# A change to a kernel

A Trainium2 kernel in raw Bass. Each change is traced through the code before it is run; then its result is given, and at the end why.

## The inputs

From the reference program:

~~~python
D_MODEL = 1024
BATCH = 1
SEQ = 256
DEPTH = 2
N_MIXERS = 4
D_FF = 2816
MEM_LEN = 256
X_HEADS = 4
X_HEAD_DIM = 128
X_WIDTH = X_HEADS * X_HEAD_DIM
POOL_WINDOWS = (2, 4, 8, 16)
POOL_GROUPS = len(POOL_WINDOWS)
POOL_GROUP_DIM = D_MODEL // POOL_GROUPS
DIFF_HEAD_DIM = 64
DIFF_HEADS = D_MODEL // (2 * DIFF_HEAD_DIM)
DIFF_QK = DIFF_HEADS * 2 * DIFF_HEAD_DIM
DIFF_V = DIFF_HEADS * 2 * DIFF_HEAD_DIM
Q_BLOCK = 128
MLSTM_HEADS = 4
MLSTM_HEAD_DIM = D_MODEL // MLSTM_HEADS
MLSTM_CONV = 4
MLSTM_CHUNK = 64
GLA_HEADS = 4
GLA_KEY_DIM = D_MODEL // 2 // GLA_HEADS
GLA_VALUE_DIM = D_MODEL // GLA_HEADS
GLA_GATE_RANK = 16
GLA_TAU = 16.0
GLA_CHUNK = 64
NORM_EPS = 1e-6
SUBLN_EPS = 1e-5
POOL_IN = D_MODEL + X_WIDTH
DIFF_IN = 2 * DIFF_QK + DIFF_V + X_WIDTH
MLSTM_IN = 4 * D_MODEL + 2 * MLSTM_HEADS + X_WIDTH
GLA_IN = 2 * GLA_HEADS * GLA_KEY_DIM + 2 * D_MODEL + GLA_GATE_RANK + X_WIDTH
MIX_OUT = D_MODEL + X_WIDTH
DEPTH_2 = 1
N_MEM = 256
NEG_INF = -1e30
def setup_inputs(seed=0):
    out = dict(first_inputs(seed))
    for name, value in second_inputs(seed + 1).items():
        if name != "x":
            out[name + "_2"] = value
    return out
def setup_inputs(seed=0):
    import zlib
    import numpy as np
    out = dict(_drawn_inputs(seed))
    spreads = {}
    factors = {'mem_norm_g': 5.274, 'diff_norm_g': 3.784}
    for name, (base, spread) in spreads.items():
        noise = np.random.default_rng([zlib.crc32(name.encode()), seed]).standard_normal(out[name].shape)
        drawn = base * np.exp(spread * noise) if base else spread * noise
        out[name] = __import__('jax').numpy.asarray(drawn.astype(out[name].dtype))
    for name, factor in factors.items():
        out[name] = (out[name] * factor).astype(out[name].dtype)
    return out
~~~

## The kernel

This version passes the check below. Parts that the changes do not touch are left out, as marked.

~~~python
import math
from contextlib import ExitStack
import numpy as np
import concourse.bass as bass
from concourse import mybir
F32 = mybir.dt.float32
F32R = mybir.dt.float32r
ALU = mybir.AluOpType
ACT = mybir.ActivationFunctionType
AX = mybir.AxisListType
P = 128
D = 1024
S = 256
KT = D // P
D_FF = 2816
MID_TILES = D_FF // P
CHUNK = 2048
POOL_WINDOWS = (2, 4, 8, 16)
RAW = 3
RING = 3
# ... lines 21 to 27 stand in the diff
FULL = ((0, 256), (256, 256))
GAINS = ["norm_g00", "norm_g01", "norm_g02", "norm_g10", "norm_g11", "norm_g12", "mem_norm_g",
         "pool_scale", "final_norm_g", "g_pre_mix", "g_post_mix", "g_pre_cross", "g_mem",
# ... lines 31 to 43 left out
def tables():
    t = np.zeros((P, N_TABLES), np.float32)
    def put(name, a):
        at, width = TABLES[name]
# ... lines 48 to 56 left out
    for name, rot, inv in (
            ("moba", 16, 500000.0 ** (-np.arange(8) * 2.0 / 16)),
            ("ret", 64, 1.0 / 10000.0 ** np.linspace(0.0, 1.0, 32))):
        half = rot // 2
# ... lines 61 to 76 left out
    for h in range(4):
        lg = np.log(1.0 - 2.0 ** (-5.0 - h))
        d = np.arange(S)[None, :] - p[:, None]
        d = np.where(d >= 0, np.exp(lg * np.maximum(d, 0)), 0.0) * 64 ** -0.5
# ... lines 81 to 86 stand in the diff
        self.chunks = []
        self.bank_reader = []
        self.c = self.e = self.read = self.m = self.y = self.j = self.u = self.aux = 0
# ... lines 90 to 102 left out
        self.late_steps = set()
        self.acts_users = 0
        self.mem_users = 0
# ... lines 106 to 111 stand in the diff
        return k
    def chunk(self, kind, source, amid=None, **k):
        self.chunks.append(source)
        item = dict(k, kind=kind, c=self.c, opened=amid is not None)
        if amid:
            self.add("open", chunk=item)
            amid()
        self.items.append(item)
        self.c += 1
        return item
# ... lines 122 to 143 left out
        for half in range(2):
# ... lines 145 to 155 left out
    def prep(self, gain, resid, last_down=None, double=False, wait=False):
        it = self.add("prep", gain=gain, resid=resid, first=self.acts, acts_free=self.acts_users,
                      x_new=self.x_new, y=self.y, y_chunk=self.y_chunk, x_turned=self.x_turned, n=self.stat,
                      double=double, wait=wait)
# ... lines 160 to 181 left out
    def down(self, source_name, idx, pairs, mid=None):
        for n, (pair, tiles) in enumerate(pairs):
# ... lines 184 to 186 left out
            self.last_down = self.chunk(
                "down", (source_name, idx, "rows", pair), None if last else mid, tiles=tiles, first=(n == 0),
                last=last, mixed=max(self.tile_at[t] for t in tiles), j=self.acc_j, acc_taken=self.acc_taken,
                turn=None)
        self.y += 3
        self.y_chunk = self.c
    def up(self, source, p):
# ... lines 194 to 202 stand in the diff
            self.bank_reader.append(("mid_done", 2 * (self.m + p) + t + 1))
        self.e += 2
    def bank_free(self, n):
        return [self.bank_reader[e - 2] if e >= 2 else None for e in range(self.e, self.e + n)]
    def to_read(self, n):
        for _ in range(n):
            self.read += 1
            self.bank_reader.append(("prod_read", self.read))
# ... lines 211 to 217 stand in the diff
            item["turn_mid"] = self.add("turn_mid", m=m + 1, aux=self.aux)
            self.aux += 1
# ... lines 220 to 232 stand in the diff
    def project(self, source, col, dest, at, of="x", mid=None, factors=None):
        self.chunk("cols", (*source, "cols", col), mid, dest=dest, at=at, of=of, e=self.e, factors=factors,
                   acts=self.acts if of == "x" else self.mem, free=self.bank_free(1))
        self.used(of)
        self.to_read(1)
    def project_tokens(self, source, col, dest, at, of="x", mid=None, between=None):
        for k_half in range(2):
            self.chunk("rows_half", (*source, "half", (k_half, col)), mid, e=self.e, k_half=k_half, dest=dest, at=at,
                       of=of, acts=self.acts if of == "x" else self.mem, free=self.bank_free(2))
            self.used(of)
            if between and k_half == 0:
# ... lines 244 to 250 left out
    def ticks(self, groups):
        todo = [[(unit, comp) for unit in group for comp in range(unit["comps"])] for group in groups]
        first, first_u, rest = self.j, self.u, 0
        slot_free, shown = set(), set()
        weighed, to_turn, to_show, put_out = [], [], [], []
        while todo or weighed or to_turn or to_show or put_out:
# ... lines 257 to 264 left out
            to_weigh, turned = [], None
# ... lines 266 to 346 left out
def mem_units(heads, dims, q, layer=0):
    tiles = dims // P
# ... lines 349 to 387 left out
def make_plan():
# ... lines 389 to 400 left out
    def downs(slot, name, idx, pairs, between=None):
# ... lines 402 to 405 left out
    tiles = [MEM_TILE + kt for kt in range(KT)]
# ... lines 407 to 447 left out
    down = pl.down("pool_w_out", 0, pairs_of(4, 5, 0, 1, 2, 3))
# ... lines 449 to 464 left out
    heads = [unit_of(h, comps=2, shape=CAUSAL, table="alibi", scale=2.0 ** -(h + 1), q=("q", h), k=("k", h),
                     rows=None, v=("v", h * P), out="norm") for h in range(HEADS)]
# ... lines 467 to 513 left out
    moba = [unit_of(h, shape=CAUSAL, table="mask", scale=64 ** -0.5, q=("q", h // 2), k=("k", h // 2),
                    rows=(64 * (h % 2), 64 * (h % 2) + 64), v=("v", 64 * h), v_width=64, out="mix",
                    tile=4 + h // 2, out_row=64 * (h % 2), half=h // 2 % 2, closes=h % 2 == 1) for h in range(8)]
    ret = [unit_of(h, shape=CAUSAL, table="decay", scale=1.0, q=("k", 4 + h // 2), k=("k", 6 + h // 2),
                   rows=(64 * (h % 2), 64 * (h % 2) + 64), v=("v", 512 + h * P), out="norm") for h in range(4)]
# ... lines 519 to 522 left out
    def roped_slot(dest, at, which, read, units=()):
# ... lines 524 to 593 left out
def tokens_first(a):
    return np.ascontiguousarray(np.asarray(a)[0].reshape(2, P, D).transpose(1, 0, 2))
def lay_out_chunk(inputs, source, out):
    name, idx, how, at = source
    w = inputs[name][idx]
    if how == "gate_up":
        pair, k_half = at
        v = w.reshape(KT, P, 2, D_FF)[4 * k_half:4 * k_half + 4, :, :, 2 * P * pair:2 * P * (pair + 1)]
        out.reshape(P, 4, 2, 2 * P)[...] = v.transpose(1, 0, 2, 3)
    elif how == "half":
        k_half, col = at
        v = w.reshape(2, 4, P, -1)[k_half][:, :, col:col + 512]
        out.reshape(P, 4, 512)[...] = v.transpose(1, 0, 2)
# ... lines 607 to 612 stand in the diff
    else:
        out.reshape(P, 8, COLS)[...] = w.reshape(8, P, COLS).transpose(1, 0, 2)
def build(nc, A, plan):
    items = plan.items
    N = plan.c
    assert len(plan.chunks) == N
    with ExitStack() as ctx:
        def sb(name, shape, dt=F32):
            return ctx.enter_context(nc.sbuf_tensor(name, shape, dt))
        def sem(name):
            return ctx.enter_context(nc.semaphore(name))
        raw = sb("raw", [P, RAW, CHUNK])
# ... lines 625 to 629 left out
        mix_h = sb("mix_h", [P, 12, S], F32R)
        mix_l = sb("mix_l", [P, 12, S], F32R)
# ... lines 632 to 636 left out
        four = sb("four", [P, 4, 512])
# ... lines 638 to 665 left out
        rotated = sq[:, 4:6, :]
        unread = [sq[:, 2 * b:2 * b + 2, :].rearrange("p a b -> p (a b)") for b in range(4)]
        p_slots = [four[:, 0, :], four[:, 1, :], sq[:, 6:8, :].rearrange("p a b -> p (a b)")]
# ... lines 669 to 674 stand in the diff
        minus_half = stats[:, 16:18]
        rstd = {"x": stats[:, 8:10], "mem": stats[:, 10:12], "one": stats[:, 12:14], "y": stats[:, 14:16]}
        rb_of = {"x": rb[:, 0], "mem": rb[:, 1]}
# ... lines 678 to 697 left out
        raw_loaded = [sem(f"raw_loaded{n}") for n in range(RAW)]
        vecs_loaded = sem("vecs_loaded")
        piece_loaded = [[sem(f"piece_loaded{c}{k}") for k in range(4)] for c in range(RAW)]
# ... lines 701 to 712 left out
        lo_done = sem("lo_done")
        chunk_used = sem("chunk_used")
        half_done = sem("half_done")
        group_done = sem("group_done")
# ... lines 717 to 722 stand in the diff
        x_new = sem("x_new")
        x_turned = sem("x_turned")
        early_hi = sem("early_hi")
        early_lo = sem("early_lo")
# ... lines 727 to 743 left out
        turned = sem("turned")
# ... lines 745 to 768 left out
        def output_at(unit):
            if unit["out_tiles"] == 2 or unit["half"] == 0:
# ... lines 771 to 773 left out
            return (prod[it["e"] % 2], prod[(it["e"] + 1) % 2], aux[:].rearrange("p (a b) -> p a b", a=2), o_bank)[g]
        def reader(engine, told):
            if told:
# ... lines 777 to 788 stand in the diff
        @block.sync
        def _(sp):
            weights = A["weights"]
            sp.dma_start(vecs[:], A["vecs"]).then_inc(vecs_loaded, 16)
            for c in range(2):
                for k in range(4):
                    if k % 2 == 0:
                        kt = 4 * c + k
                        sp.dma_start(q_t[:, kt:kt + 2], A["x_t"][:, kt:kt + 2]).then_inc(xt_loaded[kt // 2], 16)
                    sp.dma_start(raw[:, c, quarter(k)], weights[c][:, quarter(k)]).then_inc(piece_loaded[c][k], 16)
            for k in range(4):
# ... lines 800 to 814 stand in the diff
                sp.wait_ge(x_new, first + n + 1)
                sp.dma_start(A["out"][:, t, cols], x[:, t, cols]).then_inc(stored, 16)
            sp.wait_ge(stored, 64)
        @block.gpsimd
        def _(pool):
            pool.memset(mem_v[:, 0, 0:512], 0.0).then_inc(ready, 1)
            state = {"own": 0}
            def own(ins):
                ins.then_inc(pool_step, 1)
                state["own"] += 1
                pool.wait_ge(pool_step, state["own"])
            def statistic(it):
# ... lines 827 to 830 left out
                else:
                    pool.wait_ge(squared, plan.squares[n])
                own(pool.tensor_tensor(ms[:, t], ss[n % 2][:, t, 0], ss[n % 2][:, t, 1], ALU.add))
                if it["of"] == "xf":
                    own(pool.tensor_tensor(ms, ms, rstd["one"], ALU.mult))
                    own(pool.tensor_tensor(ms, ms, rstd["one"], ALU.mult))
                own(pool.tensor_scalar(root[:, t], ms[:, t], 1.0 / D, 1e-6, ALU.mult, ALU.add))
                if it["of"] == "xf":
                    own(pool.tensor_tensor(root, root, minus_half, ALU.pow))
                    pool.tensor_tensor(r, root, rstd["one"], ALU.mult).then_inc(rstd_done, 1)
                else:
                    pool.tensor_tensor(r[:, t], root[:, t], minus_half[:, t], ALU.pow).then_inc(rstd_done, 1)
            own(pool.memset(minus_half, -0.5))
            next_row = None
            for it in items:
# ... lines 846 to 852 stand in the diff
                        next_row = None
                    if it["n"] == 0:
                        pool.wait_ge(chunk_used, 1)
                        pool.dma_start(tabs[:, FIRST_TABLES:], A["tabs"][:, FIRST_TABLES:]).then_inc(late_tabs_loaded, 16)
                        pool.dma_start(lamb, A["lambda"]).then_inc(lam_loaded, 16)
# ... lines 858 to 863 stand in the diff
                    pool.dma_start(obuf[:], A["mem2_t"]).then_inc(mem_loaded, 16)
                elif kind == "head_sum":
                    h, n = it["head"] % 4, it["n"]
                    pool.wait_ge(hn_squared, n + 1)
                    if it["which"] == "diff":
                        own(pool.tensor_scalar(hn_ms[:, h], hn_ss[:, h], 1.0 / P, 0.0, ALU.mult, ALU.add))
                        own(pool.tensor_tensor(hn_ms[:, h], hn_ms[:, h], hn_eps[:, h], ALU.add))
                    else:
                        own(pool.tensor_scalar(hn_ms[:, h], hn_ss[:, h], 1.0 / P, 1e-6, ALU.mult, ALU.add))
                    pool.tensor_tensor(hn_r[:, h], hn_ms[:, h], minus_half, ALU.pow).then_inc(hn_rooted, 1)
                elif kind == "second_squares":
                    next_row = (xf_done, 4, 1)
                elif kind == "post_sums" and it["row"] < 3:
                    next_row = (y_copied, it["y_copied"] + 4, it["row"] + 1)
        @block.tensor
        def _(pe):
            seen = {"x": 0, "mem": 0, "mem2": 0}
            pending = []
            def piece_ready(c, k):
                if k < 3:
                    pe.wait_ge(piece_lo, 3 * c + k + 1)
                else:
                    pe.wait_ge(lo_done, c + 1)
# ... lines 887 to 917 left out
            def turn_pending():
                while pending:
                    it, half = pending.pop(0)
# ... lines 921 to 924 left out
            def turn_mid(it):
                pe.wait_ge(mid_done, 2 * it["m"] + 2)
# ... lines 927 to 948 left out
            def tokens_chunk(it, parts):
                of = it["of"]
                lo_done_of, hi, lo, base = operand(of)
                slot, k_half = it["c"] % RING, it["k_half"]
# ... lines 953 to 982 left out
                    for i, tile in enumerate(it["tiles"]):
                        mm = token_passes(acc[b], slot, i * D + 512 * (b // 2), mix_h[:, tile, tokens(t)],
                                          mix_l[:, tile, tokens(t)], it["first"] and i == 0, it["last"] and i == 1)
# ... lines 986 to 1016 left out
            def chunk(it, parts):
                if 0 in parts:
                    if it["c"] >= RAW:
                        pe.wait_ge(lo_done, it["c"] + 1)
                    for told in it["late_readers"]:
                        reader(pe, told)
                    if it["kind"] == "down":
                        if "mid" in it:
                            pe.wait_ge(mid_lo, it["mid"] + 1)
                        else:
                            pe.wait_ge(mixed, it["mixed"])
                        if it["first"]:
                            free_accumulators(it)
                if it["kind"] == "cols":
                    columns_chunk(it, parts)
                elif it["kind"] == "group":
                    group_chunk(it)
                elif it["kind"] == "down":
                    down_chunk(it, parts)
                else:
                    tokens_chunk(it, parts)
# ... lines 1038 to 1061 left out
                            for n in range(unit["tiles"]):
                                mm = pe.matmul(bank[:, at:at + width], dests[q][r0:r1, qt + n, t * P:(t + 1) * P],
                                               dests[k][r0:r1, kt + n, 0:width], start=(n == 0),
                                               stop=(n == unit["tiles"] - 1))
# ... lines 1066 to 1197 left out
        def _(act):
            state = {"split": 0, "target": RING}
            def split(c):
                act.wait_ge(raw_loaded[c % RAW], 16 * (c // RAW))
                if c >= RING:
                    act.wait_ge(chunk_used, c - RING + 1)
                act.copy(w_hi[:, c % RING], raw[:, c % RAW]).then_inc(hi_done, 1)
# ... lines 1205 to 1221 left out
            def split_piece(c, k):
                act.wait_ge(piece_loaded[c][k], 16)
                act.copy(w_hi[:, c, quarter(k)], raw[:, c, quarter(k)]).then_inc(hi_done if k == 3 else piece_hi, 1)
# ... lines 1225 to 1227 left out
            for it in items:
# ... lines 1229 to 1231 left out
                elif kind in ("up", "cols", "rows_half", "down", "group"):
                    flush()
                    if kind == "rows_half" and it["k_half"] and it["dest"] == "rg":
                        act.wait_ge(rstd_done, it["stat"])
                        for t in range(2):
                            if t:
                                act.wait_ge(chunk_used, it["c"] + 1)
                            else:
                                act.wait_ge(half_done, it["half"])
# ... lines 1241 to 1246 stand in the diff
                                act.wait_ge(chunk_used, it["c"] + 1)
                            else:
                                act.wait_ge(half_done, it["half"])
                            m = it["m"]
                            if m:
                                act.wait_ge(mid_done, 2 * m + t - 1)
                            act.activation(gate_s[:, t], up_bank(it, t)[:, 0:S], ACT.Silu,
                                           scale=rstd["x"][:, t:t + 1]).then_inc(silu_done, 1)
                    elif kind == "group":
                        for g in range(4):
# ... lines 1257 to 1260 left out
                            for half in range(2):
                                act.activation(mix_h[:, 2 * g + half], group_bank(it, g)[:, half], ACT.Copy,
                                               scale=gain_col("pool_scale", 2 * g + half)).then_inc(mix_hi, 1)
# ... lines 1264 to 1270 stand in the diff
                    for kt in range(KT):
                        act.wait_ge(xt_loaded[kt // 2], 16)
                        act.activation(acts_h[:, kt], q_t[:, kt], ACT.Copy, scale=gain_col(it["gain"], kt)
# ... lines 1274 to 1277 left out
                    state["split"] = RAW
                    act.wait_ge(x_loaded, 16)
                    for b in range(4):
                        t, cols = piece(b)
                        ins = square(x[:, t, cols], b, 0)
                    ins.then_inc(squared, 1)
                elif kind == "prep":
                    flush(state["target"] - 1)
                    act.wait_ge(chunk_used, it["acts_free"])
                    act.wait_ge(acts_lo, it["first"])
# ... lines 1288 to 1293 left out
                    for b in (2, 3):
                        act.wait_ge(x_new, it["x_new"] + b + 1)
                        t, cols = piece(b)
                        ins = square(x[:, t, cols], b, it["n"])
                        if b == 2 and it["resid"] != "post":
                            flush()
                    ins.then_inc(squared, 1)
                    acts_pair(it, 2)
                    acts_pair(it, 3)
                elif kind == "second_squares":
                    for b in range(4):
                        act.wait_ge(xf_done, b + 1)
                        t, cols = piece(b)
                        ins = square(x[:, t, cols], b, it["n"])
                    ins.then_inc(squared, 1)
# ... lines 1309 to 1319 left out
                elif kind == "prep_halves":
                    flush(state["target"] - 1)
                    act.wait_ge(chunk_used, it["acts_free"])
                    act.wait_ge(acts_lo, it["first"])
                    for t in range(2):
# ... lines 1325 to 1330 left out
                        for b in (t, t + 2):
                            ins = square(x[:, t, piece(b)[1]], b, it["n"])
                    ins.then_inc(squared, 1)
                elif kind == "mem_squares":
                    act.wait_ge(mem_tok_loaded, 16 * (it["which"] + 1))
                    for b in range(4):
                        t, cols = piece(b)
                        ins = square(mem_tok[:, t, cols], b, it["n"])
                    ins.then_inc(squared, 1)
                elif kind == "mem_prep":
                    act.wait_ge(mem_loaded, 16 if it["source"] == "mem" else 32)
# ... lines 1342 to 1344 left out
                        act.activation(mix_h[:, tile], mem_sources[it["source"]][:, kt], ACT.Copy,
                                       scale=gain_col(it["gain"], kt)).then_inc(mem_hi, 1)
                elif kind == "spread":
                    act.wait_ge(aux_done, it["aux"] + 1)
                    act.copy(rb_of[it["slot"]], aux[:, 0:S]).then_inc(rb_done, 1)
                elif kind == "tick":
                    if it["T"]:
                        unit, j = it["T"]
                        act.wait_ge(turned, unit["t"])
                        n = 2 * S if unit["shape"] is FULL else S + P
                        act.copy(pt_slots[unit["u"] % 2][:, 0:n], turned_at(unit)[:, 0:n]).then_inc(turned_read, 1)
                    for unit, comp, j in it["S"]:
# ... lines 1357 to 1361 left out
                        for t, (at, width) in enumerate(unit["shape"]):
                            ins = act.activation(p_slots[j % 3][:, at:at + width], src[:, at:at + width], ACT.Exp,
                                                 bias=small[:, j % 3, t:t + 1], scale=1.0 if full else -1.0,
                                                 accum_out=small[:, j % 3, 4 + t:5 + t])
                        ins.then_inc(exp_done, 1)
# ... lines 1367 to 1372 left out
                elif kind == "pool_split":
                    act.wait_ge(chunk_used, it["acts_free"])
                    act.wait_ge(acts_lo, it["first"])
                    for kt in it["kts"]:
                        act.wait_ge(pooled, 4 - kt // 2)
                        act.copy(acts_h[:, kt], pooled_u[:, kt]).then_inc(acts_hi, 1)
                elif kind == "head_sum":
# ... lines 1380 to 1383 left out
                    for t in range(2):
                        ins = act.activation(hn_unread[:, h % 2, t], output_at(it["unit"])[:, tokens(t)], ACT.Square,
                                             accum_out=hn_ss[:, h % 4, t:t + 1])
                    ins.then_inc(hn_squared, 1)
                elif kind == "head_turn":
# ... lines 1389 to 1393 left out
                    else:
                        act.copy(out, aux[:]).then_inc(mix_hi, 1)
# ... lines 1396 to 1399 left out
        def _(dve):
            state = {"split": 0, "target": RING, "own": 0}
            def split(c):
                dve.wait_ge(hi_done, c + 1)
                dve.tensor_tensor(w_lo[:, c % RING], raw[:, c % RAW], w_hi[:, c % RING].bitcast(F32),
                                  ALU.subtract).then_inc(lo_done, 1)
            def split_piece(c, k):
# ... lines 1407 to 1410 left out
                dve.tensor_tensor(w_lo[:, c, quarter(k)], raw[:, c, quarter(k)], w_hi[:, c, quarter(k)].bitcast(F32),
                                  ALU.subtract).then_inc(lo_done if k == 3 else piece_lo, 1)
# ... lines 1413 to 1417 left out
            def own(ins):
                ins.then_inc(dve_step, 1)
                state["own"] += 1
                dve.wait_ge(dve_step, state["own"])
            def lo_pair(it, bank):
                dve.wait_ge(acts_hi, it["first"] + 2 * bank + 2)
                for i in range(2):
                    kt = 2 * bank + i
                    dve.scalar_tensor_tensor(out=acts_l[:, kt], in0=acc[bank][:, i * S:(i + 1) * S],
                                             scalar=gain_col(it["gain"], kt), in1=acts_h[:, kt].bitcast(F32),
                                             op0=ALU.mult, op1=ALU.subtract).then_inc(acts_lo, 1)
            def add_piece(it, b):
                t, cols = piece(b)
                if it["resid"] == "post":
                    dve.scalar_tensor_tensor(out=x[:, t, cols], in0=ybuf[:, t, cols], scalar=rstd["y"][:, t:t + 1],
                                             in1=x[:, t, cols], op0=ALU.mult, op1=ALU.add).then_inc(x_new, 1)
# ... lines 1434 to 1438 left out
                dve.scalar_tensor_tensor(out=x[:, t, cols], in0=acc[b], scalar=it["resid"], in1=x[:, t, cols],
                                         op0=ALU.mult, op1=ALU.add).then_inc(x_new, 1)
            def scaled_output(it, n):
# ... lines 1442 to 1444 left out
                dve.tensor_tensor(ybuf[:, t, cols], acc[b], grow[:, cols], ALU.mult).then_inc(y_copied, 1)
            def add_half(it, t):
                dve.wait_ge(rstd_done, it["n"] - 1 + t)
                dve.wait_ge(y_copied, it["y_copied"] + 2 * t + 2)
                for b in (t, t + 2):
                    cols = piece(b)[1]
# ... lines 1451 to 1459 stand in the diff
                                             op1=ALU.subtract).then_inc(lo_done_of, 1)
            def weights(unit, comp, j):
                p = p_slots[j % 3]
                if unit["table"] == "decay":
                    dve.wait_ge(score_done, unit["scored"][comp])
                    reader(dve, unit["slot_free"])
                    dve.tensor_tensor(p[:, 0:S + P], score_at(j)[:, 0:S + P],
                                      table("decay")[:, unit["head"] * 384:(unit["head"] + 1) * 384],
                                      ALU.mult).then_inc(decayed, 1)
                elif unit["out"] != "norm":
                    dve.wait_ge(exp_done, unit["max_n"][comp])
                    own(dve.reciprocal(small[:, j % 3, 6:8], small[:, j % 3, 4:6]))
                    for t, (at, width) in enumerate(unit["shape"]):
                        ins = dve.tensor_scalar(p[:, at:at + width], p[:, at:at + width], small[:, j % 3, 6 + t:7 + t],
                                                None, ALU.mult)
                    ins.then_inc(weights_done, 1)
                elif comp:
                    dve.wait_ge(exp_done, unit["max_n"][comp])
                    first, second = small[:, (j - 1) % 3, 4:6], small[:, j % 3, 4:6]
# ... lines 1479 to 1484 left out
                    for t, (at, width) in enumerate(unit["shape"]):
                        ins = dve.scalar_tensor_tensor(
                            out=p[:, at:at + width], in0=p[:, at:at + width], scalar=small[:, j % 3, 2 + t:3 + t],
                            in1=p_slots[(j - 1) % 3][:, at:at + width], op0=ALU.mult, op1=ALU.add)
                    ins.then_inc(weights_done, 1)
            def tick(it):
                for unit, comp, j in it["F"]:
                    weights(unit, comp, j)
                for unit in it["L"]:
                    dve.wait_ge(o_hi, unit["o_hi"])
                    for n in range(unit["out_tiles"]):
                        dve.tensor_tensor(mix_l[:, unit["tile"] + n], output_at(unit)[:, n * S:(n + 1) * S],
                                          mix_h[:, unit["tile"] + n].bitcast(F32), ALU.subtract).then_inc(mixed, 1)
                for unit, comp, j in it["S"]:
# ... lines 1499 to 1505 left out
                    else:
                        for t, (at, width) in enumerate(unit["shape"]):
                            ins = dve.tensor_tensor_reduce(
# ... lines 1509 to 1511 left out
                        ins.then_inc(max_done, 1)
            dve.wait_ge(vecs_loaded, 16)
            own(dve.tensor_tensor(both_g[:], vecs[:, GAIN["final_norm_g"]:GAIN["final_norm_g"] + KT],
                                  vecs[:, GAIN["g_pre_mix"]:GAIN["g_pre_mix"] + KT], ALU.mult))
            for it in items:
# ... lines 1517 to 1519 left out
                elif kind in ("up", "cols", "rows_half", "down", "group"):
                    flush(state["target"] - 1 if kind == "down" and it["turn"] else None)
# ... lines 1522 to 1536 stand in the diff
                            if t:
                                dve.wait_ge(chunk_used, c + 1)
                            else:
                                dve.wait_ge(half_done, it["half"])
                            dve.tensor_scalar(tok_dests[it["dest"]][:, t, it["at"]:it["at"] + 512],
                                              prod_flat[(it["e"] + t) % 2],
                                              rstd["x" if it["of"] == "x" else "mem"][:, t:t + 1], None,
                                              ALU.mult).then_inc(prod_read, 1)
                    elif kind == "cols":
# ... lines 1546 to 1552 left out
                        if not factors:
                            dve.tensor_tensor(out, prod[it["e"] % 2], bcast(r, 2), ALU.mult).then_inc(prod_read, 1)
                        elif factors[0] == factors[1]:
                            dve.scalar_tensor_tensor(out=out, in0=prod[it["e"] % 2], scalar=factors[0], in1=bcast(r, 2),
                                                     op0=ALU.mult, op1=ALU.mult).then_inc(prod_read, 1)
                        else:
                            for n in range(2):
                                ins = dve.scalar_tensor_tensor(out=out[:, n], in0=prod[it["e"] % 2][:, n],
                                                               scalar=factors[n], in1=r, op0=ALU.mult, op1=ALU.mult)
                            ins.then_inc(prod_read, 1)
                    elif kind == "group":
                        for g in range(4):
                            for half in range(2):
                                tile = 2 * g + half
                                dve.wait_ge(mix_hi, it["mix_hi"] + 2 * g + 2)
                                dve.scalar_tensor_tensor(
                                    out=mix_l[:, tile], in0=group_bank(it, g)[:, half],
                                    scalar=gain_col("pool_scale", tile), in1=mix_h[:, tile].bitcast(F32),
                                    op0=ALU.mult, op1=ALU.subtract).then_inc(mixed, 1)
# ... lines 1572 to 1578 stand in the diff
                                      ALU.subtract).then_inc(mid_lo, 1)
                elif kind == "first_prep":
                    for kt in range(KT):
                        dve.wait_ge(acts_hi, kt + 1)
                        dve.scalar_tensor_tensor(out=acts_l[:, kt], in0=q_t[:, kt], scalar=gain_col(it["gain"], kt),
                                                 in1=acts_h[:, kt].bitcast(F32), op0=ALU.mult, op1=ALU.subtract
# ... lines 1585 to 1588 left out
                    state["split"] = RAW
# ... lines 1590 to 1605 left out
                elif kind == "second_squares":
                    dve.wait_ge(gain_row_loaded, 16)
                    dve.wait_ge(x_turned, it["x_turned"])
                    for b in range(4):
                        t, cols = piece(b)
                        dve.tensor_tensor(x[:, t, cols], x[:, t, cols], grow[:, cols], ALU.mult).then_inc(xf_done, 1)
# ... lines 1612 to 1625 left out
                elif kind == "post_sums":
                    dve.wait_ge(gain_row_loaded, 16 * (it["row"] + 1))
                    for b in range(4):
                        t, cols = piece(b)
                        dve.wait_ge(y_squared, it["y_copied"] + b + 1)
                        dve.tensor_tensor(ybuf[:, t, cols], acc[b], grow[:, cols], ALU.mult).then_inc(y_copied, 1)
                    dve.wait_ge(y_copied, it["y_copied"] + 4)
                elif kind == "mem_prep":
                    for n, (kt, tile) in enumerate(zip(it["kts"], it["tiles"])):
                        dve.wait_ge(mem_hi, it["first"] + n + 1)
                        dve.scalar_tensor_tensor(out=mix_l[:, tile], in0=mem_sources[it["source"]][:, kt],
                                                 scalar=gain_col(it["gain"], kt), in1=mix_h[:, tile].bitcast(F32),
                                                 op0=ALU.mult, op1=ALU.subtract).then_inc(mem_lo, 1)
                elif kind == "scale_x":
                    dve.wait_ge(xf_done, 4)
                    dve.wait_ge(rstd_done, it["stat"])
                    for t in range(2):
                        ins = dve.tensor_scalar(x[:, t], x[:, t], rstd["one"][:, t:t + 1], None, ALU.mult)
# ... lines 1644 to 1701 left out
                elif kind == "head_scale":
# ... lines 1703 to 1709 left out
                    else:
                        dve.wait_ge(gated, 2)
                        for t in range(2):
                            ins = dve.scalar_tensor_tensor(out=hn_on[:, h % 2, t], in0=src[:, t],
# ... lines 1714 to 1716 left out
                elif kind == "head_lo":
# ... lines 1718 to 1721 left out
                    if it["which"] == "diff":
                        dve.scalar_tensor_tensor(out=out, in0=aux[:], scalar=lam[:, 9:10], in1=hi, op0=ALU.mult,
                                                 op1=ALU.subtract).then_inc(mixed, 1)
                    else:
                        dve.tensor_tensor(out, aux[:], hi, ALU.subtract).then_inc(mixed, 1)
def number(plan):
    plan.score_reader, plan.squares = {}, {}
# ... lines 1729 to 1736 left out
    mid_aux = {}
    spreads = [it for it in plan.items if it["kind"] == "spread"]
    for it in plan.items:
        kind = it["kind"]
# ... lines 1741 to 1824 left out
        elif kind == "down":
            it["t"] = n["acc_turned"]
            it["acc3_reader"] = o_reader[1]
        if kind in ("up", "rows_half"):
            if it["k_half"]:
                n["half"] += 1
# ... lines 1831 to 1838 stand in the diff
        if kind in ("cols", "rows_half", "group", "up"):
            it["late_readers"], late_readers = late_readers, []
    assert n["mixed"] == plan.mixed
def kernel(**inputs):
# ... lines 1843 to 1845 left out
    plan = make_plan()
    number(plan)
    weights = np.empty((plan.c, P, CHUNK), np.float32)
    for n, source in enumerate(plan.chunks):
# ... lines 1850 to 1852 left out
    gains.update(mem_norm_g=inputs["mem_norm_g"], pool_scale=inputs["pool_scale"][0],
                 final_norm_g=inputs["final_norm_g"])
# ... lines 1855 to 1858 left out
    rows = np.stack([gains[name] for name in ("final_norm_g", "g_post_mix", "g_post_cross", "g_post_ffn")])
    rows = np.ascontiguousarray(np.broadcast_to(rows[:, None, :], (4, P, D)))
# ... lines 1861 to 1866 left out
    A = {k: nc.dram_tensor(f"in_{k}_dram", a.shape, F32, kind="ExternalInput").ap() for k, a in arrays.items()}
    A["out"] = nc.dram_tensor("out_dram", (P, 2, D), F32, kind="ExternalOutput").ap()
# ... lines 1869 to 1872 left out
~~~

## The check

Each version is built for the chip and then run in the instruction-level simulator with its race detector on. The run must end, and the outputs must be finite and agree with the reference within bounds. A version can fail by a data race, a semaphore race, a deadlock, NaN or inf, wrong values, a read of memory that it has not written, or a refusal by the build. The simulator fills memory that was never written with NaN and refuses most reads of bytes that still belong to an earlier tile.

## Change 1, to the kernel above

~~~diff
--- before.py
+++ after.py
@@ -21,7 +21,6 @@
 COLS = CHUNK // KT
 PAIRS = MID_TILES // 2
 MEM_TILE = 0
-MID_TILE = 8
 LAM_INIT = 0.8 - 0.6 * math.exp(-0.3 * 1)
 HEADS = 8
 CAUSAL = ((0, 128), (128, 256))
@@ -81,6 +80,10 @@
         decay += [d, d[:, 0:P]]
     put("decay", np.concatenate(decay, 1))
     return t
+def by_blocks(m):
+    return m >= PAIRS and m % PAIRS < PAIRS - 1
+def mid_tile(m):
+    return 8 + 2 * (m % 2) if m < PAIRS else 6 + 2 * (m % 3)
 class Plan:
     def __init__(self):
         self.items = []
@@ -106,6 +109,7 @@
         self.mem = 0
         self.hn = 0
         self.early_half = False
+        self.moves, self.move_behind = {}, {}
     def add(self, kind, **k):
         k["kind"] = kind
         self.items.append(k)
@@ -194,9 +198,12 @@
         for k_half in range(2):
             self.chunk("up", (*source, "gate_up", (p, k_half)), k_half=k_half, e=self.e, m=self.m + p, of="x",
                        acts=self.acts, free=self.bank_free(2), early_half=self.early_half)
-            if k_half == 0 and p:
+            if k_half == 0 and p and not by_blocks(self.m + p - 1):
                 self.add("turn_mid", m=self.m + p - 1, aux=self.aux)
                 self.aux += 1
+        if by_blocks(self.m + p):
+            self.moves[self.m + p] = len(self.moves) + 1
+            self.move_behind[self.c - 1 + 2 + RAW] = self.m + p
         self.early_half = False
         self.used("x")
         for t in range(2):
@@ -211,7 +218,7 @@
         self.e += n
     def ffn_down(self, source, p):
         m = self.m + p
-        item = self.chunk("down", (*source, "rows", p), tiles=[MID_TILE + 2 * (m % 2), MID_TILE + 2 * (m % 2) + 1],
+        item = self.chunk("down", (*source, "block_rows" if by_blocks(m) else "rows", p), tiles=[mid_tile(m), mid_tile(m) + 1],
                           first=(p == 0), last=(p == PAIRS - 1), mid=m, j=self.acc_j, acc_taken=self.acc_taken,
                           turn=None, turn_mid=None)
         if p == PAIRS - 2:
@@ -220,13 +227,15 @@
         return item
     def ffn(self, up, down, idx, between=()):
         between = list(between)
+        lag = 2 if by_blocks(self.m) else 1
         for p in range(PAIRS):
             self.up((up, idx), p)
-            if p:
-                self.ffn_down((down, idx), p - 1)
+            if p >= lag:
+                self.ffn_down((down, idx), p - lag)
             if between and p >= 2:
                 between.pop(0)()
-        self.last_down = self.ffn_down((down, idx), PAIRS - 1)
+        for p in range(PAIRS - lag, PAIRS):
+            self.last_down = self.ffn_down((down, idx), p)
         self.m += PAIRS
         self.y += 3
         self.y_chunk = self.c
@@ -607,6 +616,9 @@
     elif how == "cols":
         v = w.reshape(KT, P, -1)[:, :, at:at + COLS].transpose(1, 0, 2)
         out.reshape(P, KT, COLS)[...] = v
+    elif how == "block_rows":
+        v = w[2 * P * at:2 * P * (at + 1)].reshape(4, 2, 32, D).transpose(0, 2, 1, 3)
+        out.reshape(4, 32, 2, D)[...] = v
     elif how == "rows":
         v = w[2 * P * at:2 * P * (at + 1)].reshape(2, P, D).transpose(1, 0, 2)
         out.reshape(P, 2, D)[...] = v
@@ -669,6 +681,9 @@
         pt_slots = [four[:, 2, :], four[:, 3, :]]
         gate_s = four[:, 0, :].rearrange("p (t f) -> p t f", t=2)
         mid_tok = [four[:, 1 + n, :].rearrange("p (t f) -> p t f", t=2) for n in range(2)]
+        mid_cut = four[:, 1, :].rearrange("p (b t f) -> p t b f", b=4, t=2)
+        mid_blocks = four[:, 2, :]
+        mid_moved_to = four[:, 3, :]
         ss = [stats[:, at:at + 4].rearrange("p (t h) -> p t h", t=2) for at in (0, 18)]
         ms = stats[:, 4:6]
         root = stats[:, 6:8]
@@ -717,6 +732,9 @@
         prod_read = sem("prod_read")
         silu_done = sem("silu_done")
         mid_done = sem("mid_done")
+        blocks_turned = sem("blocks_turned")
+        early_blocks_moved = sem("early_blocks_moved")
+        late_blocks_moved = sem("late_blocks_moved")
         mid_hi = sem("mid_hi")
         mid_lo = sem("mid_lo")
         acc_done = sem("acc_done")
@@ -777,12 +795,20 @@
                 engine.wait_ge(by_name[told[0]], told[1])
         def up_bank(it, t):
             return acc[2 + t] if it["c"] in (2, 3) else prod_flat[(it["e"] + t) % 2]
+        moved = mid_moved_to.rearrange("p (a t n j) -> p n t a j", a=4, t=2, n=2)
+        def in_blocks(ap):
+            return ap.rearrange("p (t a j) -> p t a j", t=2, a=4)
         def quarter(k):
             return slice(k * 512, (k + 1) * 512)
         def tokens(t):
             return slice(t * P, (t + 1) * P)
         def piece(b):
             return b % 2, slice(512 * (b // 2), 512 * (b // 2) + 512)
+        def move_blocks(engine, token_blocks, done):
+            for a in token_blocks:
+                for b in range(4):
+                    engine.dma_start(mid_moved_to[32 * b:32 * b + 32, a * P:(a + 1) * P],
+                                     mid_blocks[32 * a:32 * a + 32, b * P:(b + 1) * P]).then_inc(done, 16)
         block = ctx.enter_context(nc.Block())
         def bcast(ap, n):
             return ap.unsqueeze(1).broadcast_to([P, n, S])
@@ -800,15 +826,14 @@
                 sp.dma_start(raw[:, 2, quarter(k)], weights[2][:, quarter(k)]).then_inc(piece_loaded[2][k], 16)
             sp.dma_start(x[:], A["x"]).then_inc(x_loaded, 16)
             sp.dma_start(tabs[:, 0:FIRST_TABLES], A["tabs"][:, 0:FIRST_TABLES]).then_inc(tabs_loaded, 16)
-            turns = (N - RAW) // RAW
-            with sp.Fori(0, turns, 1) as i:
-                for n in range(RAW):
-                    sp.wait_ge(lo_done, i * RAW + n + 1)
-                    sp.dma_start(raw[:, n], weights[bass.ds(i * RAW + n + RAW, 1)].rearrange("o p f -> (o p) f")
-                                 ).then_inc(raw_loaded[n], 16)
-            for c in range(RAW * (turns + 1), N):
+            for c in range(RAW, N):
                 sp.wait_ge(lo_done, c - RAW + 1)
                 sp.dma_start(raw[:, c % RAW], weights[c]).then_inc(raw_loaded[c % RAW], 16)
+                if c in plan.move_behind:
+                    m = plan.move_behind[c]
+                    sp.wait_ge(blocks_turned, plan.moves[m])
+                    sp.wait_ge(mid_lo, m)
+                    move_blocks(sp, (0, 1), early_blocks_moved)
             first = items[-1]["x_new"]
             for n, b in enumerate(BY_TOKENS):
                 t, cols = piece(b)
@@ -846,7 +871,7 @@
                 kind = it["kind"]
                 if kind == "stat":
                     statistic(it)
-                    if next_row:
+                    if next_row and it.get("half") != 0:
                         done, count, row = next_row
                         pool.wait_ge(done, count)
                         pool.dma_start(grow[:], A["gain_rows"][row]).then_inc(gain_row_loaded, 16)
@@ -858,6 +883,10 @@
                         pool.dma_start(k_t, A["mem_t"]).then_inc(mem_loaded, 16)
                         pool.dma_start(mem_tok, A["mem"]).then_inc(mem_tok_loaded, 16)
                         pool.dma_start(grow[:], A["gain_rows"][0]).then_inc(gain_row_loaded, 16)
+                elif kind == "up" and it["k_half"] and it["m"] in plan.moves:
+                    pool.wait_ge(blocks_turned, plan.moves[it["m"]])
+                    pool.wait_ge(mid_lo, it["m"])
+                    move_blocks(pool, (2, 3), late_blocks_moved)
                 elif kind == "load_mem2":
                     pool.wait_ge(chunk_used, it["c"])
                     pool.dma_start(mem_tok, A["mem2"]).then_inc(mem_tok_loaded, 16)
@@ -1241,6 +1270,14 @@
                             act.activation(rg[:, t], prod_flat[(it["e"] + t) % 2], ACT.Silu,
                                            scale=rstd["x"][:, t:t + 1]).then_inc(gated, 1)
                     elif kind == "up" and it["k_half"]:
+                        m = it["m"] - 1
+                        if m in plan.moves:
+                            tile = mid_tile(m)
+                            act.wait_ge(early_blocks_moved, 128 * plan.moves[m])
+                            act.wait_ge(late_blocks_moved, 128 * plan.moves[m])
+                            for n in range(2):
+                                ins = act.copy(in_blocks(mix_h[:, tile + n]), moved[:, n])
+                            ins.then_inc(mid_hi, 1)
                         act.wait_ge(rstd_done, it["stat"])
                         for t in range(2):
                             if t:
@@ -1264,7 +1301,7 @@
                     state["target"] = it["c"] + 1 + RING
                 elif kind == "turn_mid":
                     m = it["m"]
-                    tile = MID_TILE + 2 * (m % 2)
+                    tile = mid_tile(m)
                     act.wait_ge(aux_done, it["aux"] + 1)
                     act.copy(mix_h[:, tile:tile + 2].rearrange("p a b -> p (a b)"), aux[:]).then_inc(mid_hi, 1)
                 elif kind == "first_prep":
@@ -1451,9 +1488,9 @@
                     dve.scalar_tensor_tensor(out=x[:, t, cols], in0=ybuf[:, t, cols], scalar=rstd["y"][:, t:t + 1],
                                              in1=x[:, t, cols], op0=ALU.mult, op1=ALU.add).then_inc(x_new, 1)
             def lo_half(it, t, k, hi_done_of, first, lo_done_of):
-                dve.wait_ge(hi_done_of, first + 4 * k + 4)
                 for i in range(4):
                     kt = 4 * k + i
+                    dve.wait_ge(hi_done_of, first + kt + 1)
                     dve.scalar_tensor_tensor(out=acts_l[:, kt, tokens(t)], in0=acc[t + 2 * k][:, tokens(i)],
                                              scalar=gain_col(it["gain"], kt),
                                              in1=acts_h[:, kt, tokens(t)].bitcast(F32), op0=ALU.mult,
@@ -1522,15 +1559,27 @@
                     c = it["c"]
                     if kind == "up" and it["k_half"]:
                         m = it["m"]
+                        if m - 1 in plan.moves:
+                            tile = mid_tile(m - 1)
+                            dve.wait_ge(mid_hi, m)
+                            for n in range(2):
+                                ins = dve.tensor_tensor(in_blocks(mix_l[:, tile + n]), moved[:, n],
+                                                        in_blocks(mix_h[:, tile + n].bitcast(F32)), ALU.subtract)
+                            ins.then_inc(mid_lo, 1)
                         dve.wait_ge(rstd_done, it["stat"])
                         for t in range(2):
                             dve.wait_ge(silu_done, 2 * m + t + 1)
-                            if m >= 2 and t == 0:
+                            if it["turned"] and t == 0:
                                 dve.wait_ge(aux_done, it["turned"])
-                            dve.scalar_tensor_tensor(
-                                out=mid_tok[m % 2][:, t], in0=up_bank(it, t)[:, S:2 * S],
-                                scalar=rstd["x"][:, t:t + 1], in1=gate_s[:, t], op0=ALU.mult, op1=ALU.mult
-                            ).then_inc(mid_done, 1)
+                            out, up, gate = mid_tok[m % 2][:, t], up_bank(it, t)[:, S:2 * S], gate_s[:, t]
+                            if m in plan.moves:
+                                out = mid_cut[:, t]
+                                up, gate = [a.rearrange("p (b f) -> p b f", b=4) for a in (up, gate)]
+                            dve.scalar_tensor_tensor(out=out, in0=up, scalar=rstd["x"][:, t:t + 1], in1=gate,
+                                                     op0=ALU.mult, op1=ALU.mult).then_inc(mid_done, 1)
+                        if m in plan.moves:
+                            dve.wait_ge(mid_done, 2 * m + 2)
+                            dve.transpose(mid_blocks, four[:, 1, :]).then_inc(blocks_turned, 1)
                     elif kind == "rows_half" and it["k_half"] and it["dest"] != "rg":
                         dve.wait_ge(rstd_done, it["stat"])
                         for t in range(2):
@@ -1572,7 +1621,7 @@
                     state["target"] = c + 1 + RING
                 elif kind == "turn_mid":
                     m = it["m"]
-                    tile = MID_TILE + 2 * (m % 2)
+                    tile = mid_tile(m)
                     dve.wait_ge(mid_hi, m + 1)
                     dve.tensor_tensor(mix_l[:, tile:tile + 2].rearrange("p a b -> p (a b)"), aux[:],
                                       mix_h[:, tile:tile + 2].bitcast(F32).rearrange("p a b -> p (a b)"),
@@ -1831,8 +1880,8 @@
                 it["half"] = n["half"]
             if kind == "up":
                 it["stat"] = last_stat["x"]
-                if it["k_half"] and it["m"] >= 2:
-                    it["turned"] = mid_aux[it["m"] - 2]
+                if it["k_half"]:
+                    it["turned"] = mid_aux[max(mid_aux)] if it["m"] and mid_aux else None
             else:
                 it["stat"] = last_stat["x" if it["of"] == "x" else "mem"]
         it["late_readers"] = []
~~~

### Trace

1. The hunks, in order.
 - Constants: `MID_TILE` goes; `by_blocks(m)` and `mid_tile(m)` arrive.
 - Plan: `moves` and `move_behind`. `up` skips `turn_mid` for block pairs, and `ffn` uses a lag of 2 for them.
 - Weights: layout `block_rows`.
 - Buffers: views `mid_cut` (`four[:,1]`), `mid_blocks` (`four[:,2]`), `mid_moved_to` (`four[:,3]`).
 - Three semaphores, the helpers `moved`, `in_blocks`, `move_blocks`.
 - SP: the `Fori` is unrolled and 8 moves are added behind some loads. Pool: the `next_row` condition, plus 8 moves per pair.
 - ACT and DVE: copy and subtract of moved blocks; DVE transpose; `lo_half` waits per `kt`.
 - Numbering: `turned`.

2. Which pairs change? PAIRS = 11. `by_blocks` holds for m = 11..20 and likewise for all pairs but the last of each later FFN (22..31 and so on). Pairs 0..10 and the last pair of each later FFN (21, 32 and so on) keep `turn_mid`. For m = 11 the lag is 2, so the order is up 11, up 12, up 13, down 11, ..., up 21, down 19, down 20, down 21. `ffn_down` at p = 9 still adds the turn of pair 21. Since `by_blocks(20)` is true, up 21 adds no turn for pair 20. Each pair gets exactly one `mid_hi` route.

3. Do the data land where the weight rows expect them? `mid_cut` puts token t*128+32a+j, feature 64b+32n+i at partition 32a+j, column 128b+64t+32n+i. A transpose of each 32×32 block moves it to partition 32a+i, column 128b+64t+32n+j. The Trainium skill's VectorE page describes that independent block transpose. The DMA copies `mid_blocks[32a.., bP..]` to `mid_moved_to[32b.., aP..]`, giving partition 32b+i, column 128a+64t+32n+j. `moved[:, n]` is ordered (t, a, j), which is token order in `in_blocks`. So tile n, partition 32b+i holds feature 64b+32n+i. `reshape(4, 2, 32, D).transpose(0, 2, 1, 3)` puts that weight row at the same partition and tile. Values close.

4. Counts. Each move has 2 blocks × 4 = 8 DMAs of 16 on SP, and the same on Pool: 128 each. ACT waits for `128 * plan.moves[m]` on both, the full total. The next move is issued only after `mid_lo >= m`, so no later DMA can help meet an earlier threshold. Pair 11 is copied in up 12: ACT makes `mid_hi` 12, DVE waits `mid_hi >= 12`, then makes `mid_lo` 12. `down` for mid = 11 waits 12. Pair 20 gives 21, the turn of 21 gives 22. These agree.

5. Are `four` slots reused too early? Pair 12 rewrites `mid_cut` and `mid_blocks` after `mid_hi >= 12`, hence after transpose 11 and all 16 DMAs. DMAs of pair 12 write `mid_moved_to` after `mid_lo >= 12`, after both ACT and DVE read it. Pair 21 writes `mid_tok[1]` = `four[:,2]`; DVE first waits `mid_hi >= 21`, so the moves of pair 20 are over. Pair 11 writes `four[:,1]`, which the turn of pair 10 reads; `turned = mid_aux[max(mid_aux)]` waits for that. The transpose reads `four[:,1]` behind `dve.wait_ge(mid_done, 2 * m + 2)`, the needed wait on its own engine.

6. Does the wider `turned` wait hang for m = 1? It asks for the turn of pair 0, whose item stands before up 1's second half. DVE already waits `mid_hi` there, and ACT raised that after `aux_done`. It is met.

7. Tiles. Pairs from 11 use 10, 6, 8, 10, ... . The copy of pair 15 into tile 6 follows down 12. Down 12 is issued before up 15, and ACT's `chunk_used` wait in up 15 covers it before the copy in up 16. MATMULs complete in program order by the Trainium skill's TensorE page. The turn of pair 21 into tile 6 comes after up 21, which follows down 18. Tiles 6 and 7 also belong to the memory tiles 0..7; the calls passed as `between` in the later FFNs are left out. The first FFN alone keeps 8..11. No printed line shows a memory write there during a later FFN.

8. Can SP block? With u the second up chunk, the move sits behind load u+5, which waits `lo_done >= u+3`. DVE flushes through u+2 before it handles chunk u. SP then waits for `blocks_turned` from chunk u, needing no later load. For pair 11 the copy is at chunk u+2, whose flush reaches u+4, already loaded. In the steady order the copy is at u+3, whose flush reaches u+5, also issued before the move. For pair 20, u+5 is down 20's successor, so the key exists. No cycle. The unrolled loads keep slot c % 3 and the same thresholds.

9. Pool waits on the same two values, in item order. Its `next_row` load now follows the statistic whose `half` is not 0. It still waits for `y_copied` first and only comes later; row readers wait `gain_row_loaded`. No missing order.

10. Operands. `moved[:, n]` has three free dimensions, and its operands are in SBUF. `mid_cut[:, t]`, the PSUM up half and the gate are all [P, 4, 64], with one PSUM tensor input. DMA stays SBUF to SBUF, with contiguous columns. Legal as far as printed.

11. `lo_half`: the old `first + 4 * k + 4` held DVE until ACT had finished bank `acc[t + 2 * k]`. Now DVE reads `tokens(i)` after `first + kt + 1`, while ACT may still read the next columns of that bank. Is a value at risk in the data flow? Both only read PSUM, and `acts_h` of that `kt` is complete if ACT counts one per `kt` in order; its lines are left out. The last value is unchanged, and bytes written are disjoint. The Trainium skill's PSUM page, however, counts ScalarE and VectorE reads of one bank and quadrant at once as a collision on hardware. `post_sums` and `lo_pair` wait by whole banks. Whether the simulator's detector reports two reads is not shown, so this remains open as the one real hazard.

12. Weighing. The block path closes in values, counts, slots and queue order. The riskiest new access of that path, ACT's read of `mid_moved_to`, closes at `act.wait_ge(late_blocks_moved, 128 * plan.moves[m])` with its early twin. Against a pass stand the unordered reads of one bank in `lo_half`, possible rather than certain to be reported, and then tiles 6 and 7 against unseen memory work. Two reads change no bytes, so a pass is the likelier forecast, with a bank conflict next.

Verdict before the run: it passes the check (chance of passing: 63 in 100).

### Result

The version failed with a data race.

~~~text
PsumBankConflict: PSUM bank conflict (core 0): DVE READ(acc0) and the earlier Activation READ(acc0) both use PSUM bank 0, partitions 0-31, and nothing orders them: the earlier instruction is Activation instruction #686 and engine DVE is only synchronized with Activation instructions through #683.
Prior Instruction I-11289 : ACT Activation out=[dt.float32r@acts_h_set+768:[[2048, 128], [1, 128]]] in=[dt.float32@acc0_set+384:[[512, 128], [1, 128]], 0, dt.float32@vecs_set+115:[[129, 128], [1, 1]], 0] func=ActivationFunctionType.Copy  update:S[early_hi]++1
Current Instruction I-13263 : DVE TensorScalarPtr wait:S[early_hi]>=1 out=[dt.float32r@acts_l_set:[[2048, 128], [1, 128]]] in=[dt.float32@acc0_set:[[512, 128], [1, 128]], dt.float32@vecs_set+112:[[129, 128], [1, 1]], dt.float32@acts_h_set:[[2048, 128], [1, 128]]] op0=AluOpType.mult reverse0=False op1=AluOpType.subtract reverse1=False apply_transpose=False is_tensor_scalar_addr=False is_scalar_tensor_tensor=True is_tensor_tensor_scan=False negate_second_output=False  update:S[early_lo]++1
~~~

## Trying a fix

Step 11 found this fault. DVE's TensorScalarPtr passes early_hi >= 1 and reads acc0 columns 0..127 while Activation #686 may still be reading acc0+384 in bank 0; DVE is synchronized only through #683. A repair can make `lo_half` wait for the bank's fourth ACT read, `first + 4 * k + 4`, before its loop.

~~~diff
--- before.py
+++ after.py
@@ -1489,7 +1489,7 @@
                                              in1=x[:, t, cols], op0=ALU.mult, op1=ALU.add).then_inc(x_new, 1)
             def lo_half(it, t, k, hi_done_of, first, lo_done_of):
+                dve.wait_ge(hi_done_of, first + 4 * k + 4)
                 for i in range(4):
                     kt = 4 * k + i
-                    dve.wait_ge(hi_done_of, first + kt + 1)
                     dve.scalar_tensor_tensor(out=acts_l[:, kt, tokens(t)], in0=acc[t + 2 * k][:, tokens(i)],
                                              scalar=gain_col(it["gain"], kt),
~~~

The single wait puts all four ACT reads of a bank before the first DVE read, as in the version that passed, and adds no count. The block path of the last FFN has not yet been exercised by the check: tiles 6 and 7 beside unseen memory work and the moves' order could hide a second fault. The trace's steps 3, 4, 5 and 8 hold on printed lines, so a pass is the likelier outcome. Chance of passing: 77 in 100.

The patched version passed the check.

The run confirms that the whole-bank wait closes the conflict and that the block path passes with it; the patched version was not run on a chip. The patch cures the fault. It takes back one hunk of the change, so DVE can no longer start on the first tile while ACT reads the rest of that bank. No other hunk was tested alone, so none is proven apart from the rest. The line before the run that steps 3, 4, 5 and 8 hold on printed lines said too much: step 8 needs the body of `flush`, and step 5 needs the matmuls of `turn_mid` and the filling of `mid_aux`, all of which are left out.

## Why change 1 failed

The deciding rule goes by bank and quadrant, not by byte. The Trainium skill's PSUM page states it: two different engines that access one bank and quadrant at the same time collide, reads against reads included, at disjoint columns too. Before the change, `dve.wait_ge(hi_done_of, first + 4 * k + 4)` kept DVE off the bank until ACT's four reads of it were done.

A run on a chip can go wrong: the page measured `PSUM_COLLISION`, status 1004 and wrong data for overlapping ScalarE and VectorE reads.

The trace in hindsight. Step 11 found the place and the rule, then left it open: "Whether the simulator's detector reports two reads is not shown". Step 12 turned that into a pass with "Two reads change no bytes". That is the false assumption: the check runs with a race detector on, and the PSUM page cited in step 11 reports wrong data for colliding reads. The absence of an order stands in the waits themselves. With `k = 0` and `first = 0` the new line gives DVE a wait of 1 where the removed line gave 4.

Step 11 itself named the whole-bank waits in `lo_pair`: `it["first"] + 2 * bank + 2` covers both tiles of its bank.

Step 8 says DVE "flushes through u+2 before it handles chunk u", although the body of `flush` is not printed. Its claim of no cycle therefore rests on unseen lines. The patched version keeps that SP loop and passed, so no hang showed there. Step 8 also miscounts for pair 20: u+1 is down 18, u+2 and u+3 are up 21, u+4 is down 19, so u+5 is down 20 itself unless a `between` call adds chunks. The key exists all the same.

To carry over. When a wait for a whole PSUM bank is split into per-tile waits, check whether the other engine still has accesses to that bank and quadrant outstanding; disjoint columns, and reads on both sides, do not make it safe.
